# A change to a kernel

A Trainium2 kernel in raw Bass. Each change is traced through the code before it is run; then its result is given, and at the end why.

## The inputs

From the reference program:

~~~python
D_MODEL = 1024
BATCH = 1
SEQ = 128
DEPTH = 1
DEC_BATCH = 1
DEC_SEQ = 2048
PAST_LEN = 128
GRID_W = 64
D_HYENA = 512
D_RET = 512
N_RET_HEADS = 4
RET_HEAD_DIM = D_RET // N_RET_HEADS
RET_CHUNK = 128
SHORT_CONV = 3
FILTER_EMB = 33
FILTER_HIDDEN = 64
N_EXPERTS = 16
EC_CAPACITY_FACTOR = 2
D_EXPERT = 1024
ROPE_BASE = 10000.0
EPS = 1e-6
IN_COLS = 3 * D_HYENA + 4 * D_RET + 2 * D_MODEL
kernel_name = "hybrid_hyena_retention_ec_dit_step"
F32 = jnp.float32
~~~

The reference program's inputs, by name, type and shape:

~~~text
x_prompt: float32 [1, 128, 1024]
x_sample: float32 [1, 2048, 1024]
state_ret_fwd: float32 [1, 1, 4, 128, 128]
state_ret_bwd: float32 [1, 1, 4, 128, 128]
c: float32 [1, 1024]
c_ctx: float32 [1024]
w_mod: float32 [1, 1024, 6144]
b_mod: float32 [1, 6144]
norm1_g: float32 [1, 1024]
w_in: float32 [1, 1024, 5632]
hy_conv_w: float32 [1, 3, 1536]
hy_conv_b: float32 [1, 1536]
hy_f_w1: float32 [1, 33, 64]
hy_f_b1: float32 [1, 64]
hy_f_freq: float32 [1, 64]
hy_f_w2: float32 [1, 64, 64]
hy_f_b2: float32 [1, 64]
hy_f_w3: float32 [1, 64, 1024]
hy_decay: float32 [1, 1024]
hy_bias: float32 [1, 512]
ret_decay_fwd: float32 [1, 4]
ret_decay_bwd: float32 [1, 4]
ret_gn_g: float32 [1, 512]
w_hy_o: float32 [1, 512, 1024]
w_ret_o: float32 [1, 512, 1024]
w_out: float32 [1, 1024, 1024]
norm2_g: float32 [1, 1024]
w_router: float32 [1, 1024, 16]
w_e_gate: float32 [1, 16, 1024, 1024]
w_e_up: float32 [1, 16, 1024, 1024]
w_e_down: float32 [1, 16, 1024, 1024]
norm_f_g: float32 [1024]
~~~

## The kernel

This version passes the check below. Parts that the changes do not touch are left out, as marked.

~~~python
import numpy as np
import concourse.bass as bass
from concourse import mybir
from contextlib import ExitStack
F32 = mybir.dt.float32
I32 = mybir.dt.int32
BF16 = mybir.dt.bfloat16
F32R = mybir.dt.float32r
ALU = mybir.AluOpType
ACT = mybir.ActivationFunctionType
AX = mybir.AxisListType
P = 128
DM = 1024
KT = DM // P
LAT, CTX = 2048, 128
NLAT = LAT // P
NT = NLAT + 1
# ... lines 18 to 21 left out
NE, CAP, CCAP = 16, 2 * LAT // 16, 2 * CTX // 16
# ... lines 23 to 25 left out
EPS = 1e-6
# ... lines 27 to 29 left out
        self.sem = sem
        self.steps, self.k, self.next = list(steps), len(steps), 0
        assert len(set(self.steps)) == self.k
    def give(self, eng):
        eng.sem_inc(self.sem, 2 * self.k)
    def at(self, rnd, step):
        return (rnd + 2) * self.k + self.steps.index(step) + 1
    def inc(self, step):
        assert self.steps[self.next % self.k] == step, (self.steps[self.next % self.k], step)
        self.next += 1
        return self.sem, 1
# ... lines 41 to 55 left out
    sb = lambda n, sh, dt=F32: ctx.enter_context(nc.sbuf_tensor(f"{phase}_{n}", sh, dt))
    pb = lambda n, sh: ctx.enter_context(nc.psum_tensor(f"{phase}_{n}", sh, F32))
    def sem(n):
        s["own"].append(s["stack"].enter_context(nc.semaphore(f"{phase}_{n}")))
        return s["own"][-1]
# ... lines 61 to 64 left out
        for sem in each if isinstance(each, list) else [each]:
            sp.sem_inc(sem, HAD)
def retire(sp, s):
    for sem in s["last"]:
# ... lines 69 to 71 left out
def constants():
# ... lines 73 to 80 left out
    ahead, behind = (32 * j + n2).ravel().astype(f8), (LAT - 32 * j - n2).ravel().astype(f8)
# ... lines 82 to 92 left out
    n1, k1 = np.arange(P)[:, None], np.arange(K1)[None, :]
    ph = -2 * np.pi * n1 * (k1 + 0.5) / P
    f1 = np.stack([np.cos(ph), np.sin(ph)], axis=2).reshape(P, P)
# ... lines 96 to 116 left out
    n1, k1 = np.arange(K1)[None, :], np.arange(K1)[:, None]
# ... lines 118 to 127 left out
    pos = np.arange(LAT)
# ... lines 129 to 150 left out
def phase_filters(nc, d, s):
# ... lines 152 to 157 left out
    with ExitStack() as ctx:
        sb, pb, sem, counted = makers(nc, ctx, s, "filters")
# ... lines 160 to 165 left out
        parts = sb("parts", [P, 2, 512])
# ... lines 167 to 176 left out
        f1 = sb("f1", [P, 2, P])
# ... lines 178 to 186 left out
        bank = pb("bank1", [P, 8, 512])
# ... lines 188 to 205 left out
        with nc.Block() as block:
# ... lines 207 to 219 left out
                        sp.wait_ge(PM.sem, PM.at(t - WB, "parts"))
# ... lines 221 to 244 left out
                        sp.wait_ge(PM.sem, PM.at(9 if p == 7 else 10, "parts"))
# ... lines 246 to 250 left out
                        sp.wait_ge(PM.sem, PM.at(11, "parts"))
# ... lines 252 to 263 left out
            def _(pe):
                for steps in (PL, PM, PR, PT, PS):
                    steps.give(pe)
                def layer(n):
# ... lines 268 to 271 left out
                    w, src = (w1, zt) if n < 5 else (w2, hid1)
# ... lines 273 to 275 left out
                    pe.wait_ge(AM.sem, AM.at(t - 1, "parts"))
# ... lines 277 to 281 left out
                    pe.wait_ge(AM.sem, AM.at(t, "parts"))
                    pe.wait_ge(AR.sem, AR.at(t - 1, "row"))
                    pe.matmul(pmt[0:2, :], sel[:], parts[:, t % 2, :], start=True, stop=True).then_inc(*PR.inc("row"))
                def taps_mm(p):
                    if p >= 2:
                        pe.wait_ge(VT.sem, VT.at(2 * p - 3, "taps"))
                    to = pt[2 * (p % 2):2 * (p % 2) + 2]
# ... lines 289 to 379 left out
                    act.wait_ge(PM.sem, PM.at(t, "parts"))
# ... lines 381 to 424 left out
            def _(v):
# ... lines 426 to 447 left out
                def taps_of(t):
# ... lines 449 to 452 left out
                    src = pt[t % 4]
# ... lines 454 to 526 left out
    sb = lambda n, sh, dt=F32: ctx.enter_context(nc.sbuf_tensor(n, sh, dt))
    sem = lambda n: ctx.enter_context(nc.semaphore(n))
# ... lines 529 to 572 left out
def phase_tokens(nc, d, s):
    with ExitStack() as ctx:
        sb, pb, sem, counted = makers(nc, ctx, s, "tokens")
# ... lines 576 to 590 left out
        eps = sb("eps", [P, 1])
# ... lines 592 to 619 left out
        VF = counted("dve_front", ["rstd"] + [f"h{k}" for k in range(KT // 2, KT)] + ["low"])
# ... lines 621 to 954 left out
def phase_hyena_in(nc, d, s):
    GR = N2 // 4
    NB = len(COLUMNS)
    with ExitStack() as ctx:
        sb, pb, sem, counted = makers(nc, ctx, s, "hyin")
# ... lines 960 to 968 left out
        f1 = sb("f1u", [P, 2 * P])
# ... lines 970 to 986 left out
        AW, VW = (counted(f"{n}_w_hy", [f"w{m}" for m in range(3)]) for n in ("act", "dve"))
# ... lines 988 to 1006 left out
        with nc.Block() as block:
# ... lines 1008 to 1047 left out
            def _(pe):
# ... lines 1049 to 1076 left out
                for i in range(CB):
                    for m in range(3):
                        slot = (3 * i + m) % 2
                        pe.wait_ge(VW.sem, VW.at(i, f"w{m}"))
                        for b, (at, n) in enumerate(COLUMNS):
# ... lines 1082 to 1084 left out
                            to = pz[:, bank(i, m, b), 0:n]
# ... lines 1086 to 1099 left out
            def _(act):
# ... lines 1101 to 1103 left out
                def split(i, m):
                    slot = (3 * i + m) % 2
# ... lines 1106 to 1125 left out
                for m in range(len(PIECES)):
                    act.wait_ge(hld[m % 4], 16 * (m // 4 + 1))
                    src, at = piece(m)
# ... lines 1129 to 1155 left out
            def _(v):
# ... lines 1157 to 1159 left out
                def split(i, m):
                    slot = (3 * i + m) % 2
# ... lines 1162 to 1183 left out
                for m in range(len(PIECES)):
                    v.wait_ge(h_act, m + 1)
                    src, at = piece(m)
# ... lines 1187 to 1216 left out
def phase_middle(nc, d, s):
# ... lines 1218 to 1223 left out
    with ExitStack() as ctx:
        sb, pb, sem, counted = makers(nc, ctx, s, "middle")
# ... lines 1226 to 1255 left out
        eps = sb("eps5", [P, 1])
# ... lines 1257 to 1264 left out
        bank = pb("bank4", [P, 8, 512])
        pk, pu, pq = bank[:, 0:2, :], bank[:, 2:4, :], bank[:, 4, :]
        pS, pO, pY = bank[:, 5, :], bank[:, 6, :], bank[:, 7, :]
        py, pcr, pcy = bank[:, 0:4, :], bank[:, 0:2, :], bank[:, 4, :]
# ... lines 1269 to 1286 left out
        VF = counted("dve_mask", ["p"])
# ... lines 1288 to 1454 left out
                        pe.wait_ge(AS.sem, AS.at(LASTP, "k1"))
# ... lines 1456 to 1652 left out
        sb, pb, sem, counted = makers(nc, ctx, s, "merge")
# ... lines 1654 to 1669 left out
        py = pb("py6", [P, 2, 2, 512])
# ... lines 1671 to 1920 left out
def phase_out(nc, d, s):
    LOOP = NLAT - 2
    with ExitStack() as ctx:
        sb, pb, sem, counted = makers(nc, ctx, s, "out")
# ... lines 1925 to 1938 left out
        ml = sb("mT_low", [P, 2, KT, P], F32R)
# ... lines 1940 to 1944 left out
        eps = sb("eps6", [P, 1])
# ... lines 1946 to 1962 left out
        AF, VF = counted("act_m", ["high"]), counted("dve_m", ["low"])
# ... lines 1964 to 1966 left out
        def slot(t, h):
            return 2 if isinstance(t, int) and t == NT - 1 else h
        with nc.Block() as block:
            @block.sync
            def _(sp):
# ... lines 1972 to 1979 left out
                def stores(t, h, k, more):
                    at, ahead = (t * P, (t + 2) * P) if isinstance(t, int) else (sp.snap(t * P), sp.snap((t + 2) * P))
# ... lines 1982 to 2021 left out
            def _(pe):
# ... lines 2023 to 2045 left out
                def parts(t, h):
                    pe.wait_ge(VB.sem, VB.at(t, "hT"))
                    pe.wait_ge(AB.sem, AB.at(t, "hT"))
                    pe.wait_ge(AR.sem, AR.at(t - 2, "ex"))
                    for q in range(KT):
                        c = 32 * (q % 4)
                        mm = pe.matmul(pr[c:c + 32, h, P:2 * P], wr[:, q, :], hT[:, h, q, :], start=(q < 4), stop=(q >= 4))
                    mm.then_inc(*PQ.inc("q"))
# ... lines 2054 to 2076 left out
            def _(act):
# ... lines 2078 to 2098 left out
                def parts(t, h):
                    act.wait_ge(PQ.sem, PQ.at(t, "q"))
                    act.activation(part[:, h, :], pr[:, h, P:2 * P], ACT.Copy).then_inc(*AQ.inc("q"))
# ... lines 2102 to 2133 left out
            def _(v):
# ... lines 2135 to 2138 left out
                def front(t, h):
                    v.wait_ge(AF.sem, AF.at(t, "high"))
                    v.tensor_tensor(ml[:, h].rearrange("p a b -> p (a b)"), mT[:, h].rearrange("p a b -> p (a b)"), mh[:, h].rearrange("p a b -> p (a b)").bitcast(F32),
                                    ALU.subtract).then_inc(*VF.inc("low"))
# ... lines 2143 to 2145 left out
                for j, (c, k) in enumerate(PIECES):
                    v.wait_ge(w_act, j + 1)
                    v.tensor_tensor(wl[:, k:k + 2, c:c + 512], w[:, k:k + 2, c:c + 512],
                                    wh[:, k:k + 2, c:c + 512].bitcast(F32), ALU.subtract).then_inc(w_dve, 1)
                front(1, 1)
                v.wait_ge(ldw, 16 * 9)
                v.scalar_tensor_tensor(scale[:], scale[:], 1.0, gn[:].unsqueeze(1).broadcast_to([P, 2, DM]),
                                       ALU.add, ALU.mult).then_inc(cv, 1)
                v.wait_ge(cv, 2)
                def total(t, h, k, n):
# ... lines 2156 to 2159 left out
                    v.tensor_tensor(x[:, h, :], x[:, h, :], t1[:], ALU.add).then_inc(*VA.inc("x"))
                def norm(t, h, k, n):
                    v.wait_ge(AB.sem, AB.at(t, "std"))
                    v.reciprocal(ssq[:, h:h + 1], ssq[:, h:h + 1]).then_inc(*VB.inc("rstd"))
                    if slot(t, h) < 2:
                        v.wait_ge(rst[h], 16 * k + HAD)
                    v.wait_ge(VB.sem, VB.at(t, "rstd"))
                    v.scalar_tensor_tensor(row[:, slot(t, h), 0:DM], x[:, h, :], ssq[:, h:h + 1], scale[:, n, :],
                                           ALU.mult, ALU.mult).then_inc(*VB.inc("h2a"))
                    v.wait_ge(VB.sem, VB.at(t, "h2a"))
                    v.tensor_tensor(row[:, slot(t, h), 0:DM], row[:, slot(t, h), 0:DM], shift[:, n, :], ALU.add).then_inc(*VB.inc("h2"))
# ... lines 2171 to 2177 left out
                def router(t, h):
# ... lines 2179 to 2184 left out
                    v.tensor_scalar(row[:, slot(t, h), DM:ROW], ex[:, h, :], sm[:, h:h + 1], None, ALU.mult)\
# ... lines 2186 to 2211 left out
SLOTS = CAP + CCAP
GROUPS = [(0, P), (P, P), (CAP, CCAP)]
STREAM = ["g0", "u0"] + sum([[f"g{f}", f"u{f}", f"d{f - 1}"] for f in range(1, KT)], []) + [f"d{KT - 1}"]
NS = len(STREAM)
LEAD = 2
RINGS = {"gu": 4, "d": 4}
STAGES = {"gu": 4, "d": KT}
CUT = DM // 4
def place(name):
    return ("d", int(name[1])) if name[0] == "d" else ("gu", 2 * int(name[1]) + (name[0] == "u"))
def named(kind, n):
    return f"d{n}" if kind == "d" else f"{'gu'[n % 2]}{n // 2}"
# ... lines 2224 to 2229 stand in the diff
        wh = {kind: sb(f"w_high_{kind}", [P, RINGS[kind], DM], F32R) for kind in RINGS}
        wl = {kind: sb(f"w_low_{kind}", [P, RINGS[kind], DM], F32R) for kind in RINGS}
        caps = sb("caps", [P, 2])
        lay = sb("pos_slot", [P, 5, P])
# ... lines 2234 to 2240 stand in the diff
        met = sb("met", [P, 2, 3])
        digit = sb("digit", [P, 2])
        step = sb("step", [P, 2], I32)
        band, seg_b = s["band"], s["seg"]
        few = sb("few", [P, CCAP])
        need = sb("need", [P, 2])
        ends = sb("ends", [P, 2], BF16)
        below = sb("below", [P, NLAT, CAP], BF16)
        below_c = sb("below_c", [P, CCAP], BF16)
        ones = sb("ones", [P, 1], BF16)
        ids = sb("ids", [P, 2, 3], I32)
        sids = sb("sids", [P, 2, 3], I32)
# ... lines 2253 to 2258 left out
        full_c = sb("full_context", [P, KT, CCAP])
# ... lines 2260 to 2266 left out
        rms = sb("final_rms", [P, NT + 3])
        eps = sb("final_eps", [P, 1])
        cid = sb("final_cid", [P, 1], I32)
        arr, prob, over, tie, scan = (ye[:].rearrange("p a b -> p (a b)")[:, 3 * P * n:3 * P * n + 3 * P]
# ... lines 2271 to 2274 left out
        bank = pb("bank9", [P, 8, 512])
        pg, pu, pd, pcx, px = bank[:, 0, :], bank[:, 1, :], bank[:, 2:6, :], bank[:, 6, :], bank[:, 7, :]
        pr, pi, pn = bank[:, 2:4, :], bank[:, 7, SLOTS:SLOTS + 8], bank[:, 6, 0:3]
        def first(n):
            at, m = GROUPS[n]
            return bank[:, 2 * n:2 * n + 2, :].rearrange("p a b -> p (a b)")[:, 0:KT * m].rearrange("p (k c) -> p k c", c=m)
        ldc, stored = sem("ld_c9"), sem("stored_by_out")
        ldb = s["ld_band"]
        rld = {kind: [sem(f"ld_raw_{kind}{j}") for j in range(STAGES[kind])] for kind in STAGES}
        ga, g0 = sem("gather"), [sem(f"gather_first{n}") for n in range(len(GROUPS))]
        sc = [sem(f"added{h}") for h in range(2)]
        pc = sem("pool_spare")
# ... lines 2287 to 2298 stand in the diff
        P0, A0, V0 = (counted(f"{n}_xT_first", [f"g{n}" for n in range(len(GROUPS))]) for n in ("pe", "act", "dve"))
        PD = counted("pe_dn", [f"d{n}" for n in range(4)])
        AW, VW = counted("act_high", STREAM), counted("dve_low", STREAM)
        AG = counted("act_g", [f"g{f}" for f in range(KT)])
        AX, VX = (counted(f"{n}_xT", [f"x{k}" for k in range(KT)]) for n in ("act", "dve"))
        VG = counted("dve_hid", [f"{n}{f}" for f in range(KT) for n in "mcl"])
        AH = counted("act_hid", [f"h{f}" for f in range(KT)])
        AC = counted("act_ctx", [f"c{j}" for j in range(4)])
        VM = counted("dve_below", [f"m{n}" for n in range(NLAT)] + ["mc"])
        VI = counted("dve_ids", ["i0", "i2"])
        VK = counted("dve_keep", ["s0", "s2", "v0", "v2"])
        VD = counted("dve_dn", [f"d{n}" for n in range(4)] + ["c"])
        LAST = NE - 1
        BATCHES = [(0, 5), (5, 9), (9, 14), (14, NT)]
# ... lines 2313 to 2318 left out
        AF = counted("act_final", [n for b, (t0, t1) in enumerate(BATCHES) for n in [f"sq{t}" for t in range(t0, t1)] + [f"std{b}"]] +
                     ["r0", "r1", "r2", "rstd"])
        VF = counted("dve_final", ["one", "eps", "cid"] + [n for b, (t0, t1) in enumerate(BATCHES)
                                                          for n in [f"inv{b}"] + [f"y{t}" for t in range(t0, t1)]] +
                     ["s0", "s1", "s2", "inv", "o0", "o1", "o2"])
        two = below[:].rearrange("p n c -> p (n c)").bitcast(F32)
        spots = [spot[:], two[:, 0:DM], two[:, DM:2 * DM]] + [xs[:, n, 0:DM] for n in range(3)] +                 [ye[:, n, :] for n in range(3)] + [raw["gu"][:, n, :] for n in range(3)]
        def turn_of(t):
            return SPOT[:t].count(SPOT[t])
# ... lines 2328 to 2331 left out
        def tile_out(t):
            return d["y_sample"][t * P:t * P + P, :] if t < NLAT else d["y_prompt"]
# ... lines 2334 to 2336 left out
        def ahead(e, at):
# ... lines 2338 to 2340 left out
        with nc.Block() as block:
            @block.sync
            def _(sp):
                for each, value in s["open"]:
                    sp.wait_ge(each, value)
                sp.sem_inc(stored, 1)
                for dst, src in ((caps[:], d["caps"]), (slot[:], d["slot"])):
                    sp.dma_start(dst, src).then_inc(ldc, 16)
# ... lines 2349 to 2351 left out
                def loads(e):
                    for at, name in enumerate(STREAM):
# ... lines 2354 to 2356 left out
                        sp.wait_ge(VW.sem, VW.at(r, freed))
# ... lines 2358 to 2366 left out
            def _(pe):
                for steps in (PW, PI, PX, PD, P0):
                    steps.give(pe)
                pe.sem_inc(PX.sem, KT)
                for steps in (QB, QC, Q1):
                    steps.give(pe)
                pe.wait_ge(R0.sem, R0.at(0, "as"))
                for n in range(3):
                    pe.transpose(pr[:, 0, P * n:P * n + P], arr[:, n, :], s["ident"][:])
                pe.transpose(pr[:, 0, 3 * P:4 * P], spread, s["ident"][:]).then_inc(*Q1.inc("prob"))
                for i in range(DIGITS):
                    pe.wait_ge(PB.sem, PB.at(i, "reach"))
                    for t in range(CCAP):
                        mm = pe.matmul(pn, seg_b[:, 0:P], reach[:, :, t], start=(t == 0), stop=(t == CCAP - 1))
# ... lines 2381 to 2389 stand in the diff
                    mm = pe.transpose(pr[:, 1, P * n:P * n + P], scan[:, n, :], s["ident"][:])
# ... lines 2391 to 2402 stand in the diff
                        mm = pe.transpose(to[:, at:at + m], xs[0:m, n, P * q:P * q + P], s["ident"][0:m, 0:m])
                    mm.then_inc(*PX.inc(f"x{q}"))
                def turn_next(e, q):
                    if q == 0:
                        pe.wait_ge(ga, e * 48)
                    if q or e > 1:
                        pe.wait_ge(VX.sem, VX.at(e, f"x{q - 1}") if q else VX.at(e - 1, f"x{KT - 1}"))
                    else:
                        pe.wait_ge(V0.sem, V0.at(0, "g2"))
                    turn(q, px)
                def column(e, h, f, name, to):
                    w = place(f"{name}{f}")[1] % RINGS["gu"]
                    high, low = wh["gu"], wl["gu"]
                    pe.wait_ge(VW.sem, VW.at(e, f"{name}{f}"))
                    for q in range(KT):
                        cut = slice(P * q, P * q + P)
                        mm = product(pe, to[:, 0:SLOTS], (high[:, w, cut], low[:, w, cut]), (xh[:, h, q, :], xl[:, h, q, :]),
                                     q == 0, q == KT - 1)
                    mm.then_inc(*PW.inc(f"{name}{f}"))
                def down(e, f):
# ... lines 2423 to 2425 left out
                    pe.wait_ge(VW.sem, VW.at(e, f"d{f}"))
                    pe.wait_ge(VG.sem, VG.at(e, f"l{f}"))
                    for n in range(4):
                        if first:
                            pe.wait_ge(VD.sem, VD.at(e - 1, f"d{n}"))
# ... lines 2431 to 2437 left out
                def down_context(e):
                    pe.wait_ge(AC.sem, AC.at(e - 1, "c3"))
                    for f in range(KT):
                        for c in range(4):
                            mm = pe.matmul(pcx[32 * c:32 * c + CCAP, 0:CUT], full_c[:, f, :], raw["d"][:, f, CUT * c:CUT * c + CUT],
# ... lines 2443 to 2447 left out
                for n, (at, m) in enumerate(GROUPS):
# ... lines 2449 to 2453 left out
                def body(e, h, k, one, two):
                    for f in range(KT):
                        if f == 0:
                            if e:
                                pe.wait_ge(VX.sem, VX.at(e, f"x{KT - 1}"))
                            else:
                                pe.wait_ge(V0.sem, V0.at(0, "g2"))
# ... lines 2461 to 2464 left out
                        pe.wait_ge(VG.sem, VG.at(e, f"c{f - 1}") if f else VG.at(e - 1, f"c{KT - 1}"))
# ... lines 2466 to 2470 left out
                    if two:
                        pe.wait_ge(VX.sem, VX.at(e + 1, f"x{KT - 1}"))
# ... lines 2473 to 2477 left out
            def _(act):
# ... lines 2479 to 2481 left out
                act.sem_inc(AX.sem, KT)
# ... lines 2483 to 2491 left out
                def splits(e, f, more):
                    for at in range(3 * f + LEAD, 3 * f + LEAD + 3):
                        if at < NS or more:
                            r, to = ahead(e, at)
                            yield r, to
                def turned(e, h, q, src):
                    act.wait_ge(PX.sem, PX.at(e, f"x{q}"))
                    act.activation(xh[:, h, q, :], src[:, 0:SLOTS], ACT.Copy).then_inc(*AX.inc(f"x{q}"))
                def squares(t0, t1):
                    for t in range(t0, t1):
# ... lines 2502 to 2504 left out
                        act.activation(junk[:], spots[SPOT[t]], ACT.Square, scale=DM ** -0.5, accum_out=rms[:, t:t + 1])\
                           .then_inc(*AF.inc(f"sq{t}"))
                        for b, (t0, t1) in enumerate(BATCHES):
                            if t == t1 - 1:
                                roots(b)
                def roots(b):
                    t0, t1 = BATCHES[b]
                    act.wait_ge(AF.sem, AF.at(0, f"sq{t1 - 1}"))
                    act.wait_ge(VF.sem, VF.at(0, "eps"))
                    act.activation(rms[:, t0:t1], rms[:, t0:t1], ACT.Sqrt, bias=eps[:]).then_inc(*AF.inc(f"std{b}"))
                for at in range(LEAD):
                    split(0, at)
                for n, (at, m) in enumerate(GROUPS):
                    act.wait_ge(P0.sem, P0.at(0, f"g{n}"))
                    act.activation(xh[:, 0, :, at:at + m], first(n), ACT.Copy).then_inc(*A0.inc(f"g{n}"))
                def body(e, h, k, one, two):
                    act.activation(warm[:], s["ident"][:, 0:1], ACT.Silu)
                    for f in range(KT):
                        todo = list(splits(e, f, one))
                        for r, to in todo[0:2]:
                            split(r, to)
                        act.wait_ge(PW.sem, PW.at(e, f"g{f}"))
                        act.wait_ge(VG.sem, VG.at(e, f"c{f - 1}") if f else VG.at(e - 1, f"c{KT - 1}"))
                        act.activation(act_g[:], pg[:, 0:SLOTS], ACT.Silu).then_inc(*AG.inc(f"g{f}"))
                        if one and f >= KT // 2:
# ... lines 2530 to 2532 left out
                        for r, to in todo[2:3]:
                            split(r, to)
                        act.wait_ge(VG.sem, VG.at(e, f"m{f}"))
                        act.wait_ge(PW.sem, PW.at(e, f"d{f - 2}") if f >= 2 else PW.at(e - 1, f"d{f + KT - 2}"))
                        act.activation(hh[:, f % 2, :], full[:, f % 2, :], ACT.Copy).then_inc(*AH.inc(f"h{f}"))
                        if one and f >= KT // 2:
# ... lines 2539 to 2543 left out
                    act.wait_ge(CP.sem, CP.at(e - 1, "added"))
                    if final(e):
                        act.wait_ge(yst[8], 16)
                    for c in range(4):
                        act.activation(ye[0:CCAP, 2, CUT * c:CUT * c + CUT], pcx[32 * c:32 * c + CCAP, 0:CUT], ACT.Copy)\
                           .then_inc(*AC.inc(f"c{c}"))
                    if final(e):
                        for n, (at, m) in enumerate(GROUPS):
                            act.wait_ge(VF.sem, VF.at(0, f"s{n}"))
                            act.wait_ge(AF.sem, AF.at(0, f"r{n - 1}" if n else "std3"))
                            act.activation(junk[0:m, :], ye[0:m, n, :], ACT.Square, scale=DM ** -0.5,
                                           accum_out=rms[0:m, NT + n:NT + n + 1]).then_inc(*AF.inc(f"r{n}"))
                        act.wait_ge(AF.sem, AF.at(0, "r2"))
                        act.activation(rms[:, NT:NT + 3], rms[:, NT:NT + 3], ACT.Sqrt, bias=eps[:]).then_inc(*AF.inc("rstd"))
# ... lines 2558 to 2570 stand in the diff
                for b in range(2):
                    v.tensor_copy(arr[:, b, :].rearrange("p (e g) -> p e g", g=8), lat[:, b]).then_inc(*R0.inc(f"a{b}"))
                v.tensor_copy(arr[:, 2, 0:P:8], s["aff"][:, NLAT, :]).then_inc(*R0.inc("ac"))
# ... lines 2574 to 2588 stand in the diff
                for i in range(DIGITS):
                    v.wait_ge(RB.sem, RB.at(i - 1, "cand"))
                    for j in range(3):
# ... lines 2592 to 2601 stand in the diff
                                    accum_out=digit[:, 1:2]).then_inc(*RB.inc("mc"))
                    v.wait_ge(QB.sem, QB.at(i, "sum"))
                    v.tensor_scalar(met[:, 0, :], pi[:, 0:3], float(CAP), 0.0, ALU.is_ge, ALU.add,
                                    accum_out=digit[:, 0:1]).then_inc(*RB.inc("ml"))
                    v.wait_ge(RB.sem, RB.at(i, "ml"))
                    v.tensor_scalar(step[:], digit[:], float(1 << (2 * (DIGITS - 1 - i))), None, ALU.mult).then_inc(*RB.inc("step"))
                    v.wait_ge(RB.sem, RB.at(i, "step"))
                    v.tensor_tensor(cand[:], step[:].unsqueeze(2).broadcast_to([P, 2, 3]), rest[:], ALU.bitwise_or)\
                     .then_inc(*RB.inc("cand"))
                    v.tensor_tensor(thr[:], thr[:], step[:], ALU.bitwise_or).then_inc(*RB.inc("thr"))
                v.wait_ge(RB.sem, RB.at(DIGITS - 1, "thr"))
# ... lines 2613 to 2623 stand in the diff
                def running(src, a, b):
                    for n in range(2):
                        v.tensor_tensor_scan(flat(scan, n), flat(src, n), flat(src, n), 0.0, ALU.add, ALU.bypass)\
                         .then_inc(*R1.inc(f"{a}{n}"))
                    done(f"{a}1")
                    for n in range(2):
# ... lines 2630 to 2637 stand in the diff
                                           ALU.mult).then_inc(*R1.inc(f"k{n}"))
                done("k1")
                v.tensor_tensor(tie[:], tie[:], over[:], ALU.add).then_inc(*R1.inc("sel"))
                done("sel")
                running(tie, "p", "f")
                v.wait_ge(Q1.sem, Q1.at(0, "slots"))
                v.tensor_copy(need[:], pi[:, 0:2]).then_inc(*R1.inc("off"))
                done("off")
                for n in range(2):
                    v.tensor_scalar(flat(scan, n), flat(scan, n), need[:, n:n + 1], None, ALU.add)\
                     .then_inc(*R1.inc(f"q{n}"))
                v.wait_ge(Q1.sem, Q1.at(0, "pos"))
# ... lines 2650 to 2659 stand in the diff
                def numbers(e, h, k):
                    v.wait_ge(PI.sem, PI.at(e, "ids"))
                    if e == 2:
                        for sem in g0:
                            v.wait_ge(sem, 16)
                    elif e > 2:
                        v.wait_ge(ga, e * 48 - 96)
                    v.tensor_copy(ids[:, h, 0:2], pi[:, 0:2]).then_inc(*VI.inc("i0"))
                    v.tensor_scalar(ids[0:CCAP, h, 2:3], pi[0:CCAP, 2:3], float(LAT), None, ALU.add)\
                     .then_inc(*VI.inc("i2"))
                def split(e, at):
# ... lines 2671 to 2674 left out
                    v.tensor_tensor(wl[kind][:, w, :], raw[kind][:, n % STAGES[kind], :], wh[kind][:, w, :].bitcast(F32),
                                    ALU.subtract).then_inc(*VW.inc(name))
                def turned(e, h, q, src):
                    v.wait_ge(AX.sem, AX.at(e, f"x{q}"))
                    v.tensor_tensor(xl[:, h, q, :], src[:, 0:SLOTS], xh[:, h, q, :].bitcast(F32), ALU.subtract)\
                     .then_inc(*VX.inc(f"x{q}"))
                def keep(e, h):
# ... lines 2682 to 2686 left out
                    v.wait_ge(CP.sem, CP.at(e - 2, "added"))
                    v.wait_ge(VI.sem, VI.at(e, "i2"))
                    v.tensor_copy(sids[:, h, 0:2], ids[:, h, 0:2]).then_inc(*VK.inc("s0"))
                    v.tensor_copy(sids[0:CCAP, h, 2:3], ids[0:CCAP, h, 2:3]).then_inc(*VK.inc("s2"))
                    v.tensor_copy(vals[:, h, 0:2], xs[:, 0:2, take(e + DM, 1)].rearrange("p a b -> p (a b)"))\
                     .then_inc(*VK.inc("v0"))
                    v.tensor_copy(vals[0:CCAP, h, 2:3], xs[0:CCAP, 2, take(e + DM, 1)]).then_inc(*VK.inc("v2"))
                def scaled(b):
                    t0, t1 = BATCHES[b]
                    v.wait_ge(AF.sem, AF.at(0, f"std{b}"))
                    v.reciprocal(rms[:, t0:t1], rms[:, t0:t1]).then_inc(*VF.inc(f"inv{b}"))
                    v.wait_ge(VF.sem, VF.at(0, f"inv{b}"))
# ... lines 2699 to 2708 stand in the diff
                passed_context(1)
                for at in range(LEAD):
                    split(0, at)
                for n, (at, m) in enumerate(GROUPS):
                    v.wait_ge(A0.sem, A0.at(0, f"g{n}"))
                    v.tensor_tensor(xl[:, 0, :, at:at + m], first(n), xh[:, 0, :, at:at + m].bitcast(F32), ALU.subtract)\
                     .then_inc(*V0.inc(f"g{n}"))
                keep(0, 0)
                numbers(1, 1, 0)
                def body(e, h, k, one, two):
                    for f in range(KT):
                        todo = [ahead(e, at) for at in range(3 * f + LEAD, 3 * f + LEAD + 3) if at < NS or one]
                        for r, to in todo[0:2]:
                            split(r, to)
                        if two and f < 6:
                            if f == 0:
                                v.wait_ge(PI.sem, PI.at(e + 1, "ids"))
                            for n in range(3 * f, min(3 * f + 3, NLAT)):
                                passed(e + 2, n)
                            if f == 5:
                                passed_context(e + 2)
                        if one and f == KT // 2:
                            keep(e + 1, 1 - h)
                        if one and f >= KT // 2:
# ... lines 2733 to 2735 left out
                        v.wait_ge(VG.sem, VG.at(e, f"l{f - 2}") if f >= 2 else VG.at(e - 1, f"l{f + KT - 2}"))
                        v.wait_ge(AH.sem, AH.at(e, f"h{f - 2}") if f >= 2 else AH.at(e - 1, f"h{f + KT - 2}"))
                        v.tensor_tensor(full[:, f % 2, :], pu[:, 0:CAP], act_g[:, 0:CAP], ALU.mult).then_inc(*VG.inc(f"m{f}"))
                        v.tensor_tensor(full_c[:, f, :], pu[:, CAP:SLOTS], act_g[:, CAP:SLOTS], ALU.mult).then_inc(*VG.inc(f"c{f}"))
                        for r, to in todo[2:3]:
                            split(r, to)
                        v.wait_ge(VG.sem, VG.at(e, f"m{f}"))
                        v.wait_ge(AH.sem, AH.at(e, f"h{f}"))
                        v.tensor_tensor(hl[:, f % 2, :], full[:, f % 2, :], hh[:, f % 2, :].bitcast(F32), ALU.subtract)\
                         .then_inc(*VG.inc(f"l{f}"))
                        if one and f >= KT // 2:
                            turned(e + 1, 1 - h, 2 * f - KT + 1, px)
                        if final(e) and f == 2:
                            v.wait_ge(VK.sem, VK.at(e, "v2"))
                            v.wait_ge(ldf, 16)
                            v.tensor_single_scalar(cid[0:CCAP, :], sids[0:CCAP, h, 2:3], CTX - 1, ALU.bitwise_and)\
                             .then_inc(*VF.inc("cid"))
# ... lines 2753 to 2756 left out
                    v.wait_ge(CP.sem, CP.at(e - 1, "added"))
# ... lines 2758 to 2760 left out
                    for n in range(4):
                        g, c = n // 2, n % 2
                        v.wait_ge(PD.sem, PD.at(e, f"d{n}"))
                        if n == 0:
                            v.wait_ge(VK.sem, VK.at(e, "v2"))
                        v.scalar_tensor_tensor(ye[:, g, 512 * c:512 * c + 512], pd[:, n, :], vals[:, h, g:g + 1],
                                               gate2[:, 0, 512 * c:512 * c + 512], ALU.mult, ALU.mult)\
                         .then_inc(*VD.inc(f"d{n}"))
                    v.wait_ge(AC.sem, AC.at(e, "c3"))
                    v.scalar_tensor_tensor(ye[0:CCAP, 2, :], ye[0:CCAP, 2, :],
                                           vals[0:CCAP, h, 2:3], gate2[0:CCAP, 1, :], ALU.mult, ALU.mult)\
                     .then_inc(*VD.inc("c"))
                    if final(e):
                        v.wait_ge(mine, 48)
                        for n, (at, m) in enumerate(GROUPS):
                            v.wait_ge(VD.sem, VD.at(e, ("d1", "d3", "c")[n]))
                            v.tensor_tensor(ye[0:m, n, :], ye[0:m, n, :], xs[0:m, n, 0:DM], ALU.add).then_inc(*VF.inc(f"s{n}"))
                        v.wait_ge(AF.sem, AF.at(0, "rstd"))
                        v.reciprocal(rms[:, NT:NT + 3], rms[:, NT:NT + 3]).then_inc(*VF.inc("inv"))
                        v.wait_ge(VF.sem, VF.at(0, "inv"))
                        for n, (at, m) in enumerate(GROUPS):
                            v.scalar_tensor_tensor(ye[0:m, n, :], ye[0:m, n, :], rms[0:m, NT + n:NT + n + 1], gf[0:m, :],
                                                   ALU.mult, ALU.mult).then_inc(*VF.inc(f"o{n}"))
                experts(v, body)
            @block.gpsimd
            def _(g):
# ... lines 2787 to 2792 stand in the diff
                    else:
                        g.wait_ge(R0.sem, R0.at(0, "bit"))
# ... lines 2795 to 2802 stand in the diff
                def gather(e, h):
                    g.wait_ge(VI.sem, VI.at(e, "i2"))
                    if e > 1:
                        g.wait_ge(PX.sem, PX.at(e - 1, f"x{KT - 1}"))
                    elif e:
# ... lines 2808 to 2818 stand in the diff
                    g.dma_start(spots[SPOT[t]], d["xacc"][t * P:t * P + P, :]).then_inc(xld[SPOT[t]], 16)
                def store_final(t):
                    g.wait_ge(VF.sem, VF.at(0, f"y{t}"))
                    g.dma_start(tile_out(t), spots[SPOT[t]]).then_inc(yst[SPOT[t]], 16)
                def finish(h):
                    for t in range(9):
                        load_final(t)
# ... lines 2826 to 2832 left out
                    g.wait_ge(VW.sem, VW.at(LAST, f"g{KT - 1}"))
# ... lines 2834 to 2837 left out
                    for n, (at, m) in enumerate(GROUPS):
# ... lines 2839 to 2843 left out
                    for m in range(SPOTS):
                        g.wait_ge(yst[m], 16 * SPOT.count(m))
                    for n, (at, m) in enumerate(GROUPS):
                        g.wait_ge(VF.sem, VF.at(0, f"o{n}"))
# ... lines 2848 to 2851 left out
                def body(e, h, k, one, two):
# ... lines 2853 to 2855 left out
                    if one:
                        gather(e + 1, 1 - h)
                    g.wait_ge(VD.sem, VD.at(e, "c"))
                    g.wait_ge(CP.sem, CP.at(e - 1, "added"))
                    carry(CP, "before", 2)
                    for n, (at, m) in enumerate(GROUPS):
                        g.indirect_dma_start(d["xacc"], bass.IndirectOffsetOnAxis(ap=sids[0:m, h, n:n + 1], axis=0),
                                             ye[0:m, n, :], None, compute_op=ALU.add).then_inc(sc[h], 16)
                    g.wait_ge(sc[h], 48 * (k + 1))
                    carry(CP, "added", 3)
# ... lines 2866 to 2868 left out
SCRATCH = {
    "mod": (2, 6 * DM), "kspec": (P, N2, DH), "cspec": (2, P, DH),
    "hT": (P, KT, TOK), "state": (NLAT, P, 512), "v": (NT, P, 512), "gs": (NT, P, 512), "qkT": (NT, P, 1024),
    "kvb": (NLAT, P, 512), "x2": (CB, P, TOK + 2), "uspec": (P, N2, DH), "uctx": (P, DH), "qspec": (P, N2, DH),
# ... lines 2873 to 2899 left out
~~~

## The check

Each version is built for the chip and then run in the instruction-level simulator with its race detector on. The run must end, and the outputs must be finite and agree with the reference within bounds. A version can fail by a data race, a semaphore race, a deadlock, NaN or inf, wrong values, a read of memory that it has not written, or a refusal by the build. The simulator fills memory that was never written with NaN and refuses most reads of bytes that still belong to an earlier tile.

## Change 1, to the kernel above

~~~diff
--- before.py
+++ after.py
@@ -2224,6 +2224,7 @@
 COUNT = {"gu": 2 * KT, "d": KT}
 def phase_experts(nc, d, s):
     DIGITS = 15
+    SPLIT = 4
     with ExitStack() as ctx:
         sb, pb, sem, counted = makers(nc, ctx, s, "experts")
         raw = {kind: sb(f"w_raw_{kind}", [P, STAGES[kind], DM]) for kind in STAGES}
@@ -2234,7 +2235,7 @@
         pos, slot = lay[:, 0:3, :], lay[:, 3:5, :].rearrange("p a b -> p (a b)")
         thr = sb("thr", [P, 2], I32)
         cand = sb("cand", [P, 2, 3], I32)
-        bit = sb("bit", [P, 2, 3], I32)
+        unit = sb("unit", [P, DIGITS - 1, 3], I32)
         rest = sb("rest", [P, 2, 3], I32)
         cnt = sb("cnt", [P, 3], BF16)
         reach = sb("reach", [P, 3, CCAP], BF16)
@@ -2287,12 +2288,13 @@
         CG, CP = counted("pool_gather", ["carry"]), counted("pool_add", ["before", "added"])
         spare = sb("spare9", [P, 4])
         R0 = counted("dve_arrange", ["zero", "a0", "a1", "ac", "as", "prob", "few", "thr", "bit"])
-        RB = counted("dve_bits", ["count", "bit", "next", "mc", "ml", "step", "cand", "thr"])
+        RB = counted("dve_bits", ["count", "next", "mc", "ml", "step", "cand", "thr"])
         PB = counted("pool_bits", ["reach"])
-        R1 = counted("dve_slots", ["gl", "gc", "need", "tl", "tc", "s0", "s1", "e0", "e1", "lim", "k0", "k1",
+        units, pool_below = sem("units"), sem("pool_below")
+        R1 = counted("dve_slots", ["tl", "tc", "s0", "s1", "e0", "e1", "gl", "gc", "need", "lim", "k0", "k1",
                                           "sel", "p0", "p1", "f0", "f1", "off", "q0", "q1", "pos", "ones"])
         QB, QC = counted("pe_bits", ["sum"]), counted("pe_bits_context", ["sum"])
-        Q1 = counted("pe_route", ["prob", "above", "ahead", "slots", "pos"])
+        Q1 = counted("pe_route", ["prob", "ahead", "above", "slots", "pos"])
         PW = counted("pe_stream", STREAM + ["context"])
         PI = counted("pe_ids", ["ids"])
         PX = counted("pe_xT", [f"x{k}" for k in range(KT)])
@@ -2381,9 +2383,9 @@
                     mm.then_inc(*QC.inc("sum"))
                     pe.wait_ge(RB.sem, RB.at(i, "count"))
                     pe.matmul(pi[:, 0:3], seg_b[:, 0:P], cnt[:], start=True, stop=True).then_inc(*QB.inc("sum"))
-                for name, ready, half, src in (("above", "gc", 0, cnt[:, 0:2]), ("ahead", "e1", 1, ends[:]), ("slots", "f1", 1, ends[:])):
+                for name, ready, half, src, at in (("ahead", "e1", 1, ends[:], 0), ("above", "gc", 0, cnt[:, 0:2], 2), ("slots", "f1", 1, ends[:], 0)):
                     pe.wait_ge(R1.sem, R1.at(0, ready))
-                    pe.matmul(pi[:, 0:2], seg_b[:, P * half:P * half + P], src, start=True, stop=True)\
+                    pe.matmul(pi[:, at:at + 2], seg_b[:, P * half:P * half + P], src, start=True, stop=True)\
                       .then_inc(*Q1.inc(name))
                 pe.wait_ge(R1.sem, R1.at(0, "q1"))
                 for n in range(3):
@@ -2391,12 +2393,20 @@
                 mm.then_inc(*Q1.inc("pos"))
                 pe.wait_ge(R1.sem, R1.at(0, "ones"))
                 def index(e):
-                    pe.wait_ge(VM.sem, VM.at(e, "mc"))
+                    if e:
+                        pe.wait_ge(VM.sem, VM.at(e, "mc"))
                     pe.wait_ge(VI.sem, VI.at(e - 1, "i2"))
                     for half in range(2):
                         for n in range(NLAT):
+                            if e == 0 and half == 0:
+                                if n < NLAT - SPLIT:
+                                    pe.wait_ge(VM.sem, VM.at(0, f"m{n}"))
+                                else:
+                                    pe.wait_ge(pool_below, n - NLAT + SPLIT + 1)
                             pe.matmul(pi[:, half:half + 1], below[:, n, P * half:P * half + P], ones[:],
                                       start=(n == 0), stop=(n == NLAT - 1))
+                    if e == 0:
+                        pe.wait_ge(VM.sem, VM.at(0, "mc"))
                     pe.matmul(pi[0:CCAP, 2:3], below_c[:], ones[:], start=True, stop=True).then_inc(*PI.inc("ids"))
                 def turn(q, to):
                     for n, (at, m) in enumerate(GROUPS):
@@ -2558,13 +2568,7 @@
                 experts(act, body)
             @block.vector
             def _(v):
-                for steps in (VG, VM, VI, VX, VK, VD, VW, VF, V0):
-                    steps.give(v)
-                v.sem_inc(VX.sem, KT)
-                v.memset(rms[:], 1.0).then_inc(*VF.inc("one"))
-                v.memset(eps[:], EPS).then_inc(*VF.inc("eps"))
-                for steps in (R0, RB, R1):
-                    steps.give(v)
+                R0.give(v)
                 v.memset(arr[:], 0.0).then_inc(*R0.inc("zero"))
                 v.wait_ge(R0.sem, R0.at(0, "zero"))
                 lat = s["aff"][:, 0:NLAT, :].rearrange("p (g b) e -> p b e g", b=2)
@@ -2574,15 +2578,17 @@
                 v.wait_ge(ldb, 16)
                 v.tensor_tensor(spread.rearrange("p (e g) -> p e g", g=8), s["aff"][:, NLAT, :].unsqueeze(2).broadcast_to([P, NE, 8]),
                                 band[:].unsqueeze(1).broadcast_to([P, NE, 8]), ALU.mult).then_inc(*R0.inc("as"))
+                for steps in (RB, R1, VG, VM, VI, VX, VK, VD, VW, VF, V0):
+                    steps.give(v)
                 v.wait_ge(Q1.sem, Q1.at(0, "prob"))
                 v.tensor_copy(prob[:].rearrange("p a b -> p (a b)"), pr[:, 0, 0:3 * P]).then_inc(*R0.inc("prob"))
                 v.tensor_reduce(few[:], pr[:, 0, 3 * P:4 * P].rearrange("p (g t) -> p t g", g=8), mybir.AxisListType.X, ALU.add)\
                  .then_inc(*R0.inc("few"))
                 v.memset(thr[:], 0).then_inc(*R0.inc("thr"))
                 for j in range(3):
-                    v.memset(cand[:, :, j:j + 1], (j + 1) << (2 * DIGITS - 2))
-                    mm = v.memset(bit[:, :, j:j + 1], (j + 1) << (2 * DIGITS - 2))
+                    mm = v.memset(cand[:, :, j:j + 1], (j + 1) << (2 * DIGITS - 2))
                 mm.then_inc(*R0.inc("bit"))
+                v.wait_ge(units, 1)
                 v.wait_ge(R0.sem, R0.at(0, "bit"))
                 parts = lambda a, n: a[:, 0:2, :] if n == 0 else a[:, 2, :]
                 flat_l = prob[:].rearrange("p a b -> p (a b)")[:, 0:2 * P]
@@ -2592,10 +2598,9 @@
                         mm = v.tensor_scalar(passing[j], flat_l, cand[:, 0, j:j + 1].bitcast(F32), 0.0, ALU.is_ge, ALU.add,
                                              accum_out=cnt[:, j:j + 1])
                     mm.then_inc(*RB.inc("count"))
-                    v.tensor_single_scalar(bit[:], bit[:], 2, ALU.logical_shift_right).then_inc(*RB.inc("bit"))
                     v.wait_ge(RB.sem, RB.at(i - 1, "thr"))
-                    v.wait_ge(RB.sem, RB.at(i, "bit"))
-                    v.tensor_tensor(rest[:], thr[:].unsqueeze(2).broadcast_to([P, 2, 3]), bit[:], ALU.bitwise_or)\
+                    v.tensor_tensor(rest[:], thr[:].unsqueeze(2).broadcast_to([P, 2, 3]),
+                                    unit[:, min(i, DIGITS - 2), :].unsqueeze(1).broadcast_to([P, 2, 3]), ALU.bitwise_or)\
                      .then_inc(*RB.inc("next"))
                     v.wait_ge(QC.sem, QC.at(i, "sum"))
                     v.tensor_scalar(met[:, 1, :], pn, float(CCAP), 0.0, ALU.is_ge, ALU.add,
@@ -2613,11 +2618,6 @@
                 v.wait_ge(ldc, 64)
                 t = lambda n: thr[:, n:n + 1].bitcast(F32)
                 done = lambda name: v.wait_ge(R1.sem, R1.at(0, name))
-                for n, name in enumerate(("gl", "gc")):
-                    v.tensor_scalar(parts(over, n), parts(prob, n), t(n), 0.0, ALU.is_gt, ALU.add,
-                                    accum_out=cnt[:, n:n + 1]).then_inc(*R1.inc(name))
-                v.wait_ge(Q1.sem, Q1.at(0, "above"))
-                v.tensor_tensor(need[:], caps[:], pi[:, 0:2], ALU.subtract).then_inc(*R1.inc("need"))
                 for n, name in enumerate(("tl", "tc")):
                     v.tensor_scalar(parts(tie, n), parts(prob, n), t(n), None, ALU.is_equal).then_inc(*R1.inc(name))
                 flat = lambda a, n: a[:].rearrange("p a b -> p (a b)")[:, 0:256] if n == 0 else a[:, 2, :]
@@ -2630,8 +2630,14 @@
                         v.tensor_copy(ends[:, n:n + 1], scan[:, 1 + n, P - 1:P]).then_inc(*R1.inc(f"{b}{n}"))
                 done("tc")
                 running(tie, "s", "e")
+                for n, name in enumerate(("gl", "gc")):
+                    v.tensor_scalar(parts(over, n), parts(prob, n), t(n), 0.0, ALU.is_gt, ALU.add,
+                                    accum_out=cnt[:, n:n + 1]).then_inc(*R1.inc(name))
                 v.wait_ge(Q1.sem, Q1.at(0, "ahead"))
-                v.tensor_tensor(need[:], need[:], pi[:, 0:2], ALU.subtract).then_inc(*R1.inc("lim"))
+                v.tensor_tensor(need[:], caps[:], pi[:, 0:2], ALU.subtract).then_inc(*R1.inc("need"))
+                done("need")
+                v.wait_ge(Q1.sem, Q1.at(0, "above"))
+                v.tensor_tensor(need[:], need[:], pi[:, 2:4], ALU.subtract).then_inc(*R1.inc("lim"))
                 done("lim")
                 for n in range(2):
                     v.scalar_tensor_tensor(flat(tie, n), flat(scan, n), need[:, n:n + 1], flat(tie, n), ALU.is_le,
@@ -2650,10 +2656,16 @@
                 v.tensor_copy(pos[:].rearrange("p a b -> p (a b)"), pr[:, 1, 0:3 * P]).then_inc(*R1.inc("pos"))
                 v.memset(ones[:], 1.0).then_inc(*R1.inc("ones"))
                 done("ones")
+                v.sem_inc(VX.sem, KT)
                 def passed(e, n):
                     g, b = n // 2, n % 2
                     v.tensor_scalar(below[:, n, :], slot[:], pos[:, b, take(e * 8 + g, 1)], None, ALU.is_ge)\
                      .then_inc(*VM.inc(f"m{n}"))
+                def passed_first():
+                    for n in range(NLAT - SPLIT):
+                        passed(0, n)
+                    v.sem_inc(VM.sem, SPLIT)
+                    VM.next += SPLIT
                 def passed_context(e):
                     v.tensor_scalar(below_c[:], slot[:, 0:CCAP], pos[:, 2, take(e * 8, 1)], None, ALU.is_ge)\
                      .then_inc(*VM.inc("mc"))
@@ -2699,10 +2711,11 @@
                     for t in range(t0, t1):
                         x = spots[SPOT[t]]
                         v.scalar_tensor_tensor(x, x, rms[:, t:t + 1], gf[:], ALU.mult, ALU.mult).then_inc(*VF.inc(f"y{t}"))
-                for n in range(NLAT):
-                    passed(0, n)
+                passed_first()
                 passed_context(0)
                 numbers(0, 0, 0)
+                v.memset(rms[:], 1.0).then_inc(*VF.inc("one"))
+                v.memset(eps[:], EPS).then_inc(*VF.inc("eps"))
                 v.wait_ge(PI.sem, PI.at(0, "ids"))
                 for n in range(NLAT):
                     passed(1, n)
@@ -2787,6 +2800,13 @@
                 g.memset(spare[:], 0.0).then_inc(pc, 1)
                 g.wait_ge(pc, 1)
                 PB.give(g)
+                for i in range(DIGITS - 1):
+                    for j in range(3):
+                        mm = g.memset(unit[:, i, j:j + 1], (j + 1) << (2 * (DIGITS - 2 - i)))
+                mm.then_inc(units, 1)
+                CG.give(g)
+                CP.give(g)
+                g.sem_inc(*CG.inc("carry"))
                 for i in range(DIGITS):
                     if i:
                         g.wait_ge(RB.sem, RB.at(i - 1, "cand"))
@@ -2795,8 +2815,6 @@
                     for j in range(3):
                         mm = g.tensor_scalar(reach[:, j, :], few[:], cand[:, 1, j:j + 1].bitcast(F32), None, ALU.is_ge)
                     mm.then_inc(*PB.inc("reach"))
-                CG.give(g)
-                CP.give(g)
                 def carry(steps, name, column):
                     g.tensor_tensor(spare[:, column:column + 1], spare[:, 0:1], spare[:, 0:1], ALU.add)\
                      .then_inc(*steps.inc(name))
@@ -2808,11 +2826,16 @@
                         g.wait_ge(P0.sem, P0.at(0, "g2"))
                     g.wait_ge(VK.sem, VK.at(e - 1, "v2"))
                     g.wait_ge(CG.sem, CG.at(e - 1, "carry"))
-                    carry(CG, "carry", 1)
+                    if e:
+                        carry(CG, "carry", 1)
                     for n, (at, m) in enumerate(GROUPS):
                         g.indirect_dma_start(xs[0:m, n, :], None, d["h2"],
                                              bass.IndirectOffsetOnAxis(ap=ids[0:m, h, n:n + 1], axis=0))\
                          .then_inc(ga if e else g0[n], 16)
+                g.wait_ge(R1.sem, R1.at(0, "pos"))
+                for n in range(NLAT - SPLIT, NLAT):
+                    g.tensor_scalar(below[:, n, :], slot[:], pos[:, n % 2, n // 2:n // 2 + 1], None, ALU.is_ge)\
+                     .then_inc(pool_below, 1)
                 g.wait_ge(stored, 1)
                 gather(0, 0)
                 def load_final(t):
~~~

### Trace

1. Hunks in order.
   - `SPLIT = 4` is added.
   - `bit` becomes `unit` [P, 14, 3] I32.
   - `RB` loses "bit". `R1` and `Q1` are reordered. Semaphores `units` and `pool_below` are new.
   - PE: "ahead" goes to `pi[:, 0:2]`, then "above" to `pi[:, 2:4]`, then "slots" to `pi[:, 0:2]`.
   - PE `index(0)` waits per n on `VM` or `pool_below`.
   - Vector: the gives move behind "as", the `bit` memsets go, and a wait on `units` comes in.
   - Vector: `rest` reads `unit`, and the gl/gc/need block moves behind `running`.
   - Vector: `passed_first` does 12 tiles and adds 4 to `VM` by `sem_inc`. The `rms` and `eps` memsets move later.
   - Pool: it fills `unit`, gives CG and CP early, raises CG by `sem_inc`, and computes `below` for n = 12..15.

2. Values of `unit`. The old code started `bit` at (j+1)<<28 and shifted right by 2 before use, so trip 0 used (j+1)<<26. `unit[:, 0]` is (j+1)<<(2*13), the same. Trip 7 gives (j+1)<<12 in both. Trip 13 gives j+1. Trip 14 gave 0 before and now reads `unit[:, 13]`, which is j+1. Does this spoil a result? `rest` feeds only `cand`, and no printed line tests `cand` after trip 14. `thr` takes `step` alone. The values hold.

3. Who writes `unit` before its first read? Pool's 42 memsets, the last with `then_inc(units, 1)`. Vector waits `units, 1` before the loop. Growth is 14*3*4 = 168 bytes against 24, so the space change is small.

4. `RB` counts. k is now 7, and the code increments count, next, mc, ml, step, cand, thr, which matches the list. At i = 0, `RB.at(-1, "thr")` = 7+7 = 14, the given value. PE's wait for "count" is (0+2)*7+1 = 15. The `RB` give comes before the first RB increment. This closes.

5. `R1` order in code: tl, tc, s0, s1, e0, e1, gl, gc, need, lim, k0, k1. The list agrees, and the assertion in `inc` is met. `Q1` increments prob, ahead, above, slots, pos and also agrees. `cnt` is overwritten by gl and gc after the last `QB` sum was awaited, so that reuse is ordered. `need` is now caps − ahead − above, the same total for counts this small.

6. Bank of `pi`. `pi = bank[:, 7, SLOTS:SLOTS + 8]` with SLOTS = 256+16 = 272, so columns 272..279 of bank 7. "ahead" writes 272:274 and "above" writes 274:276. The bytes are disjoint, but the bank and all four quadrants are the same. Both are complete matmuls with start=True, so cleared bits lose no data.

7. Are PE and Vector kept apart on bank 7? Vector issues gl and gc, then `v.wait_ge(Q1.sem, Q1.at(0, "ahead"))`, then the `need` subtraction that reads `pi[:, 0:2]`. PE has posted "ahead" after e1, so this wait is normally already met. PE then does `pe.wait_ge(R1.sem, R1.at(0, "gc"))` and writes `pi[:, 2:4]`.

   With R1 k = 22, gc is index 7, so PE's wait is 2*22+8 = 52. "need" brings 53, and PE does not wait for it. Vector waits for "above" only after `done("need")`. Completion of gc therefore releases PE's matmul just as Vector's next instruction is the bank 7 read. Nothing orders write before read or read before write.

8. Could another wait close that pair? In the old order, "above" was awaited before `need` read it. "ahead" waited for e1, which Vector issued after `need`, though e1's count reaching PE also required R1 to have passed "need". The new order has no such link.

   The Trainium skill's page on PSUM says that a TensorE write and a VectorE read in one bank and quadrant at once is a collision even at disjoint columns, and that guarding must go by bank. The separate columns do not help. This is an unordered PE write against a Vector read of one bank. The kernel elsewhere separates them: `if two` waits for `VX.at(e + 1, x7)`, the last bank 7 read of `px`, in front of the lines left out there.

9. Later `pi` uses. "slots" waits f1, issued after `lim` has counted, so the reads of 0:2 and 2:4 precede it. `index(0)` follows "ones", after "off". Both are ordered.

10. `passed_first`. VM has k = 17, given 34. m0..m11 bring 35..46 by completion. Then `v.sem_inc(VM.sem, SPLIT)` adds 4 to the same semaphore while PE waits at 35, 36 and so on. Does the increment stay behind the tiles? The PSUM page of the Trainium skill says that a sequencer instruction waits only for dispatch of prior instructions, not for their completion. With m8..m11 in flight the +4 can fill PE's waits for them, so PE may read `below` early. This is a second fault, a semaphore one, and it comes later in the run.

11. Pool's `below` tiles. `pos[:, n % 2, n // 2:n // 2 + 1]` equals `pos[:, b, g]` at e = 0. Pool waits for `R1` "pos", issued after Vector's wait on `ldc`, so `slot` is loaded. All operands lie in SBUF, which is legal for Pool. PE waits `pool_below` 1..4 for n = 12..15. Vector rewrites these tiles in `passed(1, n)` after `PI.at(0, "ids")`, hence after PE's reads. This closes.

12. CG: k = 1, given 2, and the `sem_inc` makes 3. `gather(0)` waits `CG.at(-1)` = 2, and `gather(1)` waits 3. The skipped `carry` at e = 0 balances it. `VX` gets its +8 before any x increment, and VF's "one" and "eps" keep their order. No cycle appears: PE's index(0) depends on Pool tiles that need only "pos".

13. Weighing. The slot arithmetic, counts and Pool work hold. The bank 7 pair of step 7 comes on the straight path, before `passed_first`, and both instructions are released by gc. The `VM` increment of step 10 is a semaphore race further on. The forecast is a data race in the form of a PSUM bank conflict, between the "above" matmul and the `need` read.

Verdict before the run: it fails with a data race (chance of passing: 10 in 100).

### Result

The version failed with a data race.

~~~text
PsumBankConflict: PSUM bank conflict (core 0): PE WRITE(experts_bank9) and the earlier DVE READ(experts_bank9) both use PSUM bank 7, partitions 0-31, and nothing orders them: the earlier instruction is DVE instruction #1477 and engine PE is only synchronized with DVE instructions through #1476.
Prior Instruction I-25648 : DVE TensorTensor wait:S[experts_pe_route]>=12 out=[dt.float32@experts_need_set:[[2, 128], [1, 2]]] in=[dt.float32@experts_caps_set:[[2, 128], [1, 2]], dt.float32@experts_bank9_set+3856:[[4096, 128], [1, 2]]] op=AluOpType.subtract  update:S[experts_dve_slots]++1
Current Instruction I-12827 :  PE Matmult wait:S[experts_dve_slots]>=52 out=[dt.float32@experts_bank9_set+3858:[[4096, 128], [1, 2]]] in=[dt.bfloat16@experts_cnt_set:[[3, 128], [1, 2]], dt.bfloat16@seg_set:[[256, 128], [1, 128]]] start_tensor_calc=True stop_tensor_calc=True tile_size=(128, 128) tile_position=(0, 0)  update:S[experts_pe_route]++1
~~~

## Trying a fix

Step 7 found it: PE's "above" matmul waits for `experts_dve_slots` >= 52, the count of "gc", while the bank 7 read is "need", count 53, DVE instruction #1477. PE must wait for "need". Step 10's early `v.sem_inc(VM.sem, SPLIT)` needs a wait for "m11".

~~~diff
--- before.py
+++ after.py
@@ -2384,5 +2384,5 @@
                     pe.wait_ge(RB.sem, RB.at(i, "count"))
                     pe.matmul(pi[:, 0:3], seg_b[:, 0:P], cnt[:], start=True, stop=True).then_inc(*QB.inc("sum"))
-                for name, ready, half, src, at in (("ahead", "e1", 1, ends[:], 0), ("above", "gc", 0, cnt[:, 0:2], 2), ("slots", "f1", 1, ends[:], 0)):
+                for name, ready, half, src, at in (("ahead", "e1", 1, ends[:], 0), ("above", "need", 0, cnt[:, 0:2], 2), ("slots", "f1", 1, ends[:], 0)):
                     pe.wait_ge(R1.sem, R1.at(0, ready))
                     pe.matmul(pi[:, at:at + 2], seg_b[:, P * half:P * half + P], src, start=True, stop=True)\
@@ -2665,4 +2665,5 @@
                     for n in range(NLAT - SPLIT):
                         passed(0, n)
+                    v.wait_ge(VM.sem, VM.at(0, f"m{NLAT - SPLIT - 1}"))
                     v.sem_inc(VM.sem, SPLIT)
                     VM.next += SPLIT
~~~

"need" waits only for "ahead", which PE posts before "above", so no cycle forms; count 53 also covers "gc". Vector's wait for 46 puts the +4 behind every tile increment that PE's waits count, and "mc" still ends at 51. No memory is added. The later Pool tiles, moved gives and gathers have not run past the first fault, so a hidden fault there is the main risk. Chance of passing: 84 in 100.

The patched version passed the check.

The run confirms the patched version as a whole, not on a chip; the `VM` wait was not tested alone. Both edits cure. Given up is the overlap of "above" with the `need` subtraction. "PE must wait for "need"" is too strong: Vector awaiting "above" before `need` would also close the pair. The forecast's "moved gives" is wrong: Vector's stand before its wait for "prob" and Pool's before its `DIGITS` loop, so all had already run. The printed lines show no further place to mend.

## Why change 1 failed

The PSUM page of the Trainium skill asks that different engines be kept apart per bank and quadrant, not per byte. In the earlier kernel Vector awaited "above" before reading `pi`, and PE's "ahead" waited for e1, which Vector issued after that read.

For `VM` the rule is that an increment which a wait did not count must be ordered after the wait, or after the increments that it counted. Before the change, each tile's `VM` increment came with its own completion.

A chip can be harmed. The same page says that overlapping accesses raise `PSUM_COLLISION` and that the reads mostly return wrong data, even at disjoint columns. Whether the two overlap in time was not run.

The trace in hindsight. The forecast before the first run was right, and steps 6 to 8 decided it; their 52, 53 and columns 272 to 275 recount correctly.

Step 13 is false in "both instructions are released by gc". Only the matmul waits for gc; `need` waits for "ahead" at 12 and merely follows gc in Vector's order.

Step 1 is false in "the gives move behind "as"": `R0.give(v)` now stands first.

Step 11's claim that `slot` is loaded rests partly on left-out loads behind the wait for 64.

Step 10's second fault follows from the code, but no run showed it: the first run stopped before it, and the patched version already had the wait for "m11", at 34+12 = 46, in front of the +4.

To carry over. When a reorder changes the order of matmuls and reads in one PSUM bank, check that each matmul is ordered before or after every other engine's access to the same bank and quadrant, whichever side waits, including the read issued just after the instruction that the matmul awaits. When a bare `sem_inc` makes up for skipped steps, check for each wait that does not count it that it is ordered behind the completions that the wait counts, or behind the wait itself.
